# A change to a kernel

A Trainium2 kernel in raw Bass. Each change is traced through the code before it is run; then its result is given, and at the end why.

## The inputs

From the reference program:

~~~python
D_MODEL = 1024
BATCH = 1
SEQ = 256
DEPTH = 1
N_HEADS = 8
QK_NOPE_DIM = 64
QK_ROPE_DIM = 32
V_HEAD_DIM = 64
Q_LORA_RANK = 256
KV_LORA_RANK = 256
ROPE_THETA = 10000.0
ATTN_WIDTH = N_HEADS * V_HEAD_DIM
Q_BLOCK = 128
FOURIER_GROUPS = 8
FOURIER_GROUP_DIM = 64
FOURIER_WIDTH = FOURIER_GROUPS * FOURIER_GROUP_DIM
N_BRANCHES = 2
N_EXPERT_GROUPS = 4
EXPERTS_PER_GROUP = 8
N_EXPERTS = N_EXPERT_GROUPS * EXPERTS_PER_GROUP
TOP_K_INNER = 2
D_EXPERT = 256
N_ADA = 6
EPS = 1e-6
IN_SIZES = (Q_LORA_RANK, KV_LORA_RANK, QK_ROPE_DIM, FOURIER_WIDTH, N_BRANCHES * D_MODEL)
IN_SPLITS = tuple(int(v) for v in np.cumsum(IN_SIZES)[:-1])
IN_COLS = int(sum(IN_SIZES))
DEPTH_2 = 2
GRID_W = 64
CTX_LEN = 256
HEAD_DIM = 64
NA_HEADS = D_MODEL // 2 // HEAD_DIM
NA_WIN_ROWS = 8
NA_WIN_COLS = 16
DIFF_HEAD_DIM = 64
DIFF_V_DIM = 2 * DIFF_HEAD_DIM
DIFF_HEADS = D_MODEL // 2 // DIFF_V_DIM
NA_WIDTH = NA_HEADS * HEAD_DIM
DIFF_QK_WIDTH = DIFF_HEADS * 2 * DIFF_HEAD_DIM
N_MOD = 9
def setup_inputs(seed=0):
    out = dict(first_inputs(seed))
    for name, value in second_inputs(seed + 1).items():
        if name != "x":
            out[name + "_2"] = value
    return out
def setup_inputs(seed=0):
    import zlib
    import numpy as np
    out = dict(_drawn_inputs(seed))
    spreads = {}
    factors = {'g_norm_mix': 8.0,
     'g_q_lat': 8.0,
     'g_kv_lat': 8.0,
     'b_gates': 8.0,
     'g_norm_ffn': 2.821,
     'b_router_group': 6.133,
     'b_router_expert': 8.0,
     'na_rpb_2': 6.134}
    for name, (base, spread) in spreads.items():
        noise = np.random.default_rng([zlib.crc32(name.encode()), seed]).standard_normal(out[name].shape)
        drawn = base * np.exp(spread * noise) if base else spread * noise
        out[name] = __import__('jax').numpy.asarray(drawn.astype(out[name].dtype))
    for name, factor in factors.items():
        out[name] = (out[name] * factor).astype(out[name].dtype)
    return out
~~~

## The kernel

This version passes the check below. Parts that the changes do not touch are left out, as marked.

~~~python
import concourse.bass as bass
from concourse import mybir
from contextlib import ExitStack
import numpy as np
P = 128
D = 1024
KD = D // P
S = 256
TB = S // P
EPS = 1e-6
H1, NOPE, ROPE, VD = 8, 64, 32, 64
QKD = NOPE + ROPE
LORA = 256
KL = LORA // P
NG, NE8 = 4, 8
NEXP = NG * NE8
FU = 256
D_FF = 2816
FF_UNITS = D_FF // FU
NA_H, DF_H, HD = 8, 4, 64
NKT = 2 * TB
GRID = 64
LAM_INIT = 0.2
NEG = -1e30
PAGE = 2048
SLOTS = 3
UNIT_PAGES = 3
MSLOTS = 2
ADA, FIN, MOD0, MOD1 = 0, 48, 64, 136
NMOD = 208
_o = 0
VCOL = {}
# ... lines 33 to 36 left out
NVEC = _o
# ... lines 38 to 45 left out
NPAGES = _n
MOD_AT, _n = {}, 0
for _name, _c in (("first", 8), ("gates", 13), ("moe", NEXP), ("ctx_ff", FF_UNITS), ("ff00", FF_UNITS),
                  ("mixer", 1), ("ff01", FF_UNITS), ("ff10", FF_UNITS), ("cin", 6)):
    MOD_AT[_name] = _n
    _n += _c
NMODP = _n
assert 2 * NMODP == NMOD
MOE_ADA = (FIN + 16) // 2 - MOD_AT["moe"]
MOE_CTX = MOE_ADA + 10
assert 2 * (MOD_AT["moe"] + MOE_CTX - 1) >= MOD0 + 16
def build(nc, pages, mpages, acts, vecs, mbias, small):
    f32, f32r, bf16, i32 = mybir.dt.float32, mybir.dt.float32r, mybir.dt.bfloat16, mybir.dt.int32
    ALU, ACT, AX = mybir.AluOpType, mybir.ActivationFunctionType, mybir.AxisListType
    ctx = ExitStack()
    with ctx:
        def sb(name, shape, dt=f32):
            return ctx.enter_context(nc.sbuf_tensor(name, shape, dt))
        sems = {}
        def sem(name):
            if name not in sems:
                sems[name] = ctx.enter_context(nc.semaphore(name))
            return sems[name]
        raw = sb("raw", [P, SLOTS, PAGE])
        WH = sb("WH", [P, SLOTS, PAGE], f32r)
        WL = sb("WL", [P, SLOTS, PAGE], f32r)
        mraw = sb("mraw", [P, MSLOTS, PAGE])
        MACC = sb("MACC", [P, 2, 2, FU])
        HT = sb("HT", [P, KD, S])
        CT = sb("CT", [P, KD, S])
        YH = sb("YH", [P, KD, S], f32r)
        YL = sb("YL", [P, KD, S], f32r)
        YCH = sb("YCH", [P, KD, S], f32r)
        YCL = sb("YCL", [P, KD, S], f32r)
        XR = sb("XR", [P, KD, S])
        RT = sb("RT", [P, 2 * S])
        NA_ = sb("NA_", [P, KD])
        HG = sb("HG", [P, KD])
        MODT = sb("MODT", [P, NMOD, 2])
        MB = sb("MB", [P, NMOD, 2])
        V = sb("V", [P, NVEC])
        CA = sb("CA", [P, KD, 3])
        EPSC = sb("EPSC", [P, 1])
        ONES = sb("ONES", [P, P])
        ZW = sb("ZW", [P, P], bf16)
        SIL = sb("SIL", [P, 2, S])
        HH = sb("HH", [P, 2, S], f32r)
        HL = sb("HL", [P, 2, S], f32r)
        IDENT = sb("IDENT", [P, P])
        ROTB = sb("ROTB", [P, P])
        WRT = sb("WRT", [P, KD, NG + NEXP])
        BRT = sb("BRT", [P, NG + NEXP])
        REV = sb("REV", [P, NE8])
        INVF = sb("INVF", [QKD, 1])
        CTf = CT[:].rearrange("p k t -> p (k t)")
        DFTS = CTf[:, 0:1024].rearrange("p (t c n) -> p t c n", t=TB, c=2)
        DFTD = CTf[:, 1024:1280].rearrange("p (c n) -> p c n", c=2)
        WKR = CTf[:, 1280:1536].rearrange("p (k n) -> p k n", k=KD)
        ROTA = CTf[0:QKD, 1536:1536 + QKD]
        BTN = 5
        BT0 = CTf[:, 0:BTN * 6 * GRID].rearrange("p (h r c) -> p h r c", h=BTN, r=6)
        MASK = sb("MASK", [P, GRID])
        LAMT = sb("LAMT", [P, 8])
        ST = sb("ST", [P, 32])
        R = sb("R", [P, 11008])
        def reg(off, *dims, parts=P):
            n = int(np.prod(dims))
            v = R[0:parts, off:off + n]
            names = "abcd"[:len(dims)]
            if len(dims) == 1:
                return v
            return v.rearrange(f"p ({' '.join(names)}) -> p {' '.join(names)}",
                               **{names[i]: dims[i] for i in range(1, len(dims))})
        G = reg(0, 16, S)
        QK = reg(4096, 9, S, parts=QKD)
        POSI = reg(4096, S, parts=QKD).bitcast(i32)
        ANG = reg(4352, 2, S, parts=QKD)
        AK = reg(4864, 2, S, parts=QKD)
        U2 = reg(4096, TB, 2, 512)
        KH = reg(6400, H1, S, parts=QKD)
        QL = reg(6400, 4, S)
        V1 = reg(8448, TB, H1 * VD)
        FT = reg(9472, 4, S)
        LAMV = reg(9472, 4, HD)
        CSA = reg(10496, 2, S, parts=QKD)
        P1 = XR[:, 0:4, :].rearrange("p (a b) t -> p a b t", a=2)
        PT1 = XR[:, 4:8, :].rearrange("p (a b) t -> p a b t", a=2)
        RW = reg(4096, 8, 80)
        COMBT = reg(4096 + 640, S, parts=NEXP)
        CMASK = reg(4096 + 896, S, parts=NEXP)
        QA = reg(0, 4, S)
        KA = reg(1024, 4, 2 * S)
        VA = reg(3072, NKT, 512)
# ... lines 139 to 141 left out
        CSB = reg(10368, 2, S)
        MG = XR[:, 4:8, :]
        CG = reg(0, KD, S)
        UU = reg(2048, KD, S + 2)
        VV = reg(4112, KD, S)
        BV = reg(6160, KD, S)
        def bias_of(h):
            return BT0[:, h, :, :] if h < BTN else BT1[:, h - BTN, :, :]
        PS = [ctx.enter_context(nc.psum_tensor(f"bank{b}", [P, 512], f32)) for b in range(8)]
        ACC, GU, MODB, MISC = (0, 1, 2, 3), (4, 5), 6, 7
        slot = [sem(f"page_in_{i}") for i in range(SLOTS)]
        mslot = [sem(f"mod_page_in_{i}") for i in range(MSLOTS)]
        s_hi = sem("page_hi")
        s_lo = sem("page_lo")
        s_page = sem("page_used")
        s_macc = sem("mod_summed")
        s_modp = sem("mod_product")
        s_tile = sem("tile_done")
        s_fa = sem("act_read_tile")
        s_fd = sem("dve_read_tile")
        s_modev = sem("mod_taken")
        s_hid = sem("hid_done")
        s_hx = sem("hid_step")
        s_mx = sem("mod_step")
        s_silu = sem("silu_done")
        s_sq = sem("norm_squares")
        s_rt, s_ri, s_xr, s_yf, s_y = (sem("norm_root"), sem("norm_coef"), sem("norm_scaled"), sem("norm_result"),
                                         sem("norm_split"))
        s_ac, s_dc = sem("act_chain"), sem("dve_chain")
# ... lines 171 to 191 left out
        PA = PAGE_AT
        def sums(name, page):
            tile(name, 4, ACC, "dve", page=lambda i: page if i == 3 else None)
# ... lines 195 to 238 left out
        NA_N = NA_H * TB
# ... lines 240 to 253 left out
        DF_N = DF_H * TB
# ... lines 255 to 278 left out
        prev_free, last = {}, {}
# ... lines 280 to 283 left out
        def bank(name, i=0):
            return PS[tiles[name, i][0]]
        def opened(pe, name, i=0):
            if prev_free[name, i] is not None:
                pe.wait_ge(*prev_free[name, i])
            return bank(name, i)
        def filled(eng, name, i=0):
            eng.wait_ge(*tiles[name, i][1])
            return bank(name, i)
        OPERANDS = {"y": (YH, YL), "yc": (YCH, YCL)}
        NORMS = [
# ... lines 295 to 307 left out
        NCH = 4
        SPLITS = [sum(1 for x in NORMS[:n] if x[1] in OPERANDS) for n in range(len(NORMS) + 1)]
        N_SMALL, N_MID = 12, 4
        PASSES, _u = {}, 0
        for name, n, src, routed, acc, parts in (
                ("moe", NEXP, "y", True, "acc_moe", ((MOE_ADA, (0,)), (MOE_CTX - MOE_ADA, (1, 2)), (NEXP - MOE_CTX, (1, 2)))),
                ("ctx_ff", FF_UNITS, "yc", False, "acc_ctx", ((2, (1,)), (FF_UNITS - 2, (1,)))),
                ("ff00", FF_UNITS, "y", False, "acc_00", ((2, (1,)), (FF_UNITS - 2, (1,)))),
                ("ff01", FF_UNITS, "y", False, "acc_01", ((FF_UNITS, (1,)),)),
                ("ff10", FF_UNITS, "y", False, "acc_10", ((FF_UNITS, (1,)),)),
# ... lines 318 to 337 left out
        def _(sp):
            def page(p, i=0):
                if p >= SLOTS:
                    sp.wait_ge(s_lo, i * 2 * UNIT_PAGES + (p + 1 - SLOTS))
                sp.dma_start(raw[:, p % SLOTS, :], pages[i * 2 * UNIT_PAGES + p]).then_inc(slot[p % SLOTS], 16)
            def mod_page(m, i=0):
                if m >= MSLOTS:
                    sp.wait_ge(s_macc, i * 2 + (m + 1 - MSLOTS))
                sp.dma_start(mraw[:, m % MSLOTS, :], mpages[i * 2 + m]).then_inc(mslot[m % MSLOTS], 16)
            for m in range(MOD_AT["gates"]):
                mod_page(m)
# ... lines 349 to 372 left out
                    def unit(u, i, vectors, name=name):
                        for q in range(UNIT_PAGES):
                            page(PA[name] + UNIT_PAGES * u + q, i)
                        if vectors:
                            mod_page(MOD_AT[name] + u, i)
                    units(sp, PASSES[name][6], unit)
        @block.gpsimd
        def _(pool):
            def rest(p, i=0):
                pool.wait_ge(s_hi, i * SLOTS + (p + 1))
                nc.gpsimd.tensor_tensor(WL[:, p % SLOTS, :], raw[:, p % SLOTS, :], WH[:, p % SLOTS, :].bitcast(f32),
                                        ALU.subtract).then_inc(s_lo, 1)
            with pool.Fori(0, NPAGES // SLOTS) as i:
                for q in range(SLOTS):
                    rest(q, i)
            for p in range(NPAGES // SLOTS * SLOTS, NPAGES):
                rest(p)
        @block.tensor
        def _(pe):
            mm = nc.tensor.matmul
            def mm3(out, w, x, start, stop):
                mm(out, w[0], x[0], start=start, stop=False, skip_group_check=True)
                mm(out, w[0], x[1], start=False, stop=False, skip_group_check=True)
                return mm(out, w[1], x[0], start=False, stop=stop, skip_group_check=True)
            def mm3x(out, x, w, start, stop):
                mm(out, x[0], w[0], start=start, stop=False, skip_group_check=True)
                mm(out, x[1], w[0], start=False, stop=False, skip_group_check=True)
                return mm(out, x[0], w[1], start=False, stop=stop, skip_group_check=True)
            def arrived(p, i=0):
                pe.wait_ge(s_lo, i * 2 * UNIT_PAGES + (p + 1))
                return WH[:, p % SLOTS, :], WL[:, p % SLOTS, :]
            def shaped(pair, pattern, **sizes):
                return [x.rearrange(pattern, **sizes) for x in pair]
            def mod_product(m, i=0, nv=1):
                pe.wait_ge(s_macc, i * 2 + (m + 1))
                if m:
                    pe.wait_ge(s_modev, i * 2 + m)
                for b in range(2):
                    for vi in range(nv):
                        last = mm(PS[MODB][:, 2 * b + vi:2 * b + vi + 1], MACC[:, m % 2, vi, b * P:(b + 1) * P],
                                  ONES[:, 0:1], start=True, stop=True, skip_group_check=True)
                last.then_inc(s_modp, 1)
            def norm(n):
                ps = opened(pe, f"ss{n}")
                for k in range(KD):
                    if k % 2 == 0:
                        pe.wait_ge(s_sq, NCH * n + k // 2 + 1)
                    last = mm(ps[:, 0:S], ONES[:], XR[:, k, :], start=(k == 0), stop=(k == KD - 1))
                last.then_inc(s_tile, 1)
            def y_ready(n, k=KD - 1):
                pe.wait_ge(s_y, NCH * SPLITS[n] + k // 2 + 1)
            def linear(p, ps, x, ready=None, k_tiles=KD, wcol=FU, off=0, inc=True):
                w = shaped([a[:, 0:k_tiles * wcol] for a in arrived(p)], "p (k n) -> p k n", k=k_tiles)
                for b in range(2):
                    c = off + b * P
                    for k in range(k_tiles):
                        if ready is not None and b == 0 and k % 2 == 0:
                            ready(k)
                        last = mm3(ps[:, b * S:(b + 1) * S], [a[:, k, c:c + P] for a in w], [a[:, k, :] for a in x],
                                   k == 0, k == k_tiles - 1)
                if inc:
                    last.then_inc(s_page, 1)
                return last
            Y, YC = (YH, YL), (YCH, YCL)
# ... lines 437 to 465 left out
                    def down(b, j):
                        return mm3(PS[ACC[b // 2]][:, (b % 2) * S:(b % 2 + 1) * S],
                                   [a[:, j, b * P:(b + 1) * P] for a in w], (HH[:, j, :], HL[:, j, :]), False, True)
# ... lines 469 to 483 left out
            def before(name):
                last_read.clear()
                for b in range(8):
                    last_read[b] = None
                for key in order:
                    if key[0] == name:
                        break
                    if key[0] != "ss2":
                        last_read[tiles[key][0]] = tiles[key][2]
            pe.wait_ge(sem("ones"), 1)
            for m in range(MOD_AT["gates"]):
                mod_product(m)
            norm(0)
            linear(PA["win_q"], opened(pe, "q"), Y, ready=lambda k: y_ready(0, k))
            linear(PA["win_kv"], opened(pe, "kv"), Y)
            pe.wait_ge(sem("in_small"), 16 * N_SMALL)
            pe.wait_ge(s_yf, NCH)
            ps = opened(pe, "kr")
            for k in range(KD):
                last = mm(ps[NOPE:QKD, 0:S], WKR[:, k, :], XR[:, k, :], start=(k == 0), stop=(k == KD - 1))
            last.then_inc(s_tile, 1)
            for q in range(2):
# ... lines 506 to 508 left out
            for t in range(2):
                for k in range(KL):
                    last = mm(ps[:, t * S:(t + 1) * S], ONES[:], XR[:, t * KL + k, :], start=(k == 0), stop=(k == KL - 1))
            last.then_inc(s_tile, 1)
            m = MOD_AT["gates"]
# ... lines 514 to 551 left out
            for t in range(5):
                n = 512 if t < 4 else S
                ps = opened(pe, "rot", t)
                mm(ps[0:QKD, 0:n], ROTA[:], QKf[:, t * 512:t * 512 + n], start=True, stop=True).then_inc(s_tile, 1)
            mod_product(m)
            def scores1(h):
                ps = opened(pe, f"s{h}")
                if h == 0:
                    pe.wait_ge(sem("rope1"), 1)
                for qb in range(TB):
                    last = mm(ps[:, qb * S:(qb + 1) * S], QK[:, h, qb * P:(qb + 1) * P], KH[:, h, :],
                              start=True, stop=True)
                last.then_inc(s_tile, 1)
            def turn1(h):
                ps = opened(pe, f"pt{h}")
                pe.wait_ge(sem("pn1"), h + 1)
                for kb in range(TB):
                    for qb in range(TB):
                        last = nc.tensor.transpose(ps[:, kb * S + qb * P:kb * S + (qb + 1) * P],
                                                   P1[:, h % 2, qb, kb * P:(kb + 1) * P], IDENT[:])
                last.then_inc(s_tile, 1)
            def pv1(h):
                if h % 2 == 0:
                    opened(pe, f"o{h // 2}")
                ps = bank(f"o{h // 2}")
                pe.wait_ge(sem("pt1"), h + 1)
                o = VD * (h % 2)
                for kb in range(TB):
                    last = mm(ps[o:o + VD, 0:S], V1[:, kb, h * VD:(h + 1) * VD], PT1[:, h % 2, kb, :],
                              start=(kb == 0), stop=(kb == TB - 1), skip_group_check=True)
                return last
# ... lines 583 to 619 left out
            norm(1)
            pe.wait_ge(s_yf, 2 * NCH)
            ps = opened(pe, "rt")
            for t in range(TB):
# ... lines 624 to 632 left out
            def context_norm():
                norm(2)
                pe.wait_ge(*tiles["ss2", 0][2])
# ... lines 636 to 646 left out
            def keys(nm, base):
                for q in range(2):
                    for c, x in ((0, Y), (1, YC)):
                        linear(base + q, opened(pe, f"{nm}{q}", c), x, inc=(c == 1))
            def values(nm, base):
                for q in range(2):
                    w = shaped(arrived(base + q), "p (k n) -> p k n", k=KD)
                    for c, x in ((0, Y), (1, YC)):
                        ps = opened(pe, f"{nm}{q}", c)
                        for t in range(TB):
                            for k in range(KD):
                                last = mm3x(ps[:, t * S:(t + 1) * S], [a[:, k, t * P:(t + 1) * P] for a in x],
                                            [a[:, k, :] for a in w], k == 0, k == KD - 1)
                    last.then_inc(s_page, 1)
            values("va", PA["proj_a"] + 2)
            for q in range(2):
                linear(PA["proj_a"] + 4 + q, opened(pe, "qa", q), Y)
            def turn2(name, semn, a, src):
                ps = opened(pe, name)
                pe.wait_ge(sem(semn), a + 1)
                for kt in range(NKT):
                    last = nc.tensor.transpose(ps[:, kt * P:(kt + 1) * P], src[:, kt * P:(kt + 1) * P], IDENT[:])
                last.then_inc(s_tile, 1)
            for a in range(NA_N + 1):
                if a < NA_N:
# ... lines 672 to 677 left out
                    mm(ps[:, :], QA[o:o + HD, h // 2, qb * P:(qb + 1) * P], KA[o:o + HD, h // 2, :],
                       start=True, stop=True).then_inc(s_tile, 1)
                if a >= 1:
                    b = a - 1
# ... lines 682 to 706 left out
            for a in range(DF_N + 1):
                if a < DF_N:
# ... lines 709 to 711 left out
                    for mp in range(2):
                        o = HD * mp
                        ps = opened(pe, f"sd{2 * a + mp}")
                        mm(ps[:, :], QA[o:o + HD, h, qb * P:(qb + 1) * P], KA[o:o + HD, h, :],
                           start=True, stop=True).then_inc(s_tile, 1)
                if a >= 1:
                    b = a - 1
# ... lines 719 to 727 left out
            for t in range(2):
                ps = opened(pe, "sssub", t)
                pe.wait_ge(sem("sub_sq"), t + 1)
                mm(ps[:, :], ONES[:], XR[:, 2 * t:2 * t + 2, :].rearrange("p a t -> p (a t)"),
                   start=True, stop=True).then_inc(s_tile, 1)
            for q in range(4):
                ps = opened(pe, "aout", q)
# ... lines 735 to 758 left out
        def _(act):
            f = nc.scalar.activation
            chain = [0]
            def link(ins):
                chain[0] += 1
                ins.then_inc(s_ac, 1)
                act.wait_ge(s_ac, chain[0])
            def free(ins, name, i=0):
                assert tiles[name, i][2][0] is s_fa or tiles[name, i][2][0] == s_fa
                ins.then_inc(s_fa, 1)
            def norm(n, src_ready=None):
                norm_squares(n, src_ready)
                norm_result(n)
            def norm_squares(n, src_ready=None):
                src = NORMS[n][0]
                if n:
                    act.wait_ge(s_yf, NCH * n)
                    act.wait_ge(s_y, NCH * SPLITS[n])
                for c in range(NCH):
                    if src_ready is not None:
                        src_ready(c)
                    f(XR[:, 2 * c:2 * c + 2, :], src[:, 2 * c:2 * c + 2, :], ACT.Square).then_inc(s_sq, 1)
            def norm_result(n):
                src, dst, _, _, sc, sh, vi = NORMS[n]
                ps = filled(act, f"ss{n}")
                free(f(RT[:, 0:S], ps[:, 0:S], ACT.Sqrt, bias=EPSC[:, 0:1], scale=1.0 / D), f"ss{n}")
                out = HT if dst == "h" else XR
                for c in range(NCH):
                    act.wait_ge(s_xr, NCH * n + c + 1)
                    for k in (2 * c, 2 * c + 1):
                        if sh is None:
                            last = f(out[:, k, :], XR[:, k, :], ACT.Copy, scale=NA_[:, k:k + 1])
                        else:
                            last = f(out[:, k, :], XR[:, k, :], ACT.Identity, scale=NA_[:, k:k + 1],
                                     bias=MODT[:, sh + k, vi:vi + 1])
                    last.then_inc(s_yf, 1)
            def split(p, i=0):
                if p >= SLOTS:
                    act.wait_ge(s_page, i * 2 * UNIT_PAGES + (p + 1 - SLOTS))
                act.wait_ge(slot[p % SLOTS], i * (2 * UNIT_PAGES // SLOTS * 16) + 16 * (p // SLOTS + 1))
                f(WH[:, p % SLOTS, :], raw[:, p % SLOTS, :], ACT.Copy).then_inc(s_hi, 1)
            at = [0]
            def after(p):
                while at[0] <= min(p + SLOTS, NPAGES - 1):
                    split(at[0])
                    at[0] += 1
            def ff_pass(name, between=()):
                p0, u0, n, src, routed, acc, parts = PASSES[name]
                assert at[0] == p0 + SLOTS
                def unit(u, i, vectors):
                    p = p0 + UNIT_PAGES * u
                    for j in range(2):
                        act.wait_ge(s_page, i * 2 * UNIT_PAGES + (p + j + 1))
                        f(SIL[:, j, :], PS[GU[j]][:, 0:S], ACT.Silu).then_inc(s_silu, 1)
                        if p + j + SLOTS < NPAGES:
                            split(p + j + SLOTS, i)
                    if p + 2 + SLOTS < NPAGES:
                        split(p + 2 + SLOTS, i)
                units(act, parts, unit, between)
                at[0] = p0 + UNIT_PAGES * n + SLOTS
            def soft_exp(out, ps, bias, total):
                return f(out, ps, ACT.Exp, bias=bias, accum_out=total)
            for dst, src, s_in in ((V[:], vecs, "in_vecs"), (HT[:], acts[0], "in_x"), (MB[:], mbias, "in_mb")):
                act.dma_start(dst, src).then_inc(sem(s_in), 16)
            act.wait_ge(sem("in_vecs"), 16)
            f(CA[:].rearrange("p k v -> p v k"), V[:, VCOL["c"]:VCOL["c"] + 24].rearrange("p (v k) -> p v k", v=3),
              ACT.Silu).then_inc(sem("silu_c"), 1)
            for dst, src, s_in in ((POSI, small["pos"].partition_broadcast(QKD), "in_small"),
                                   (INVF[:], small["invf"], "in_small"), (WKR, small["wkr"], "in_small"),
                                   (ROTA, small["rota"], "in_small"), (IDENT[:], small["ident"], "in_small"),
                                   (DFTD, small["dftd"], "in_small"), (DFTS, small["dfts"], "in_small"),
                                   (WRT[:], small["wrt"], "in_small"),
                                   (BRT[:], small["brt"].partition_broadcast(P), "in_small"),
                                   (MASK[:], small["mask"], "in_small"),
                                   (REV[:], small["rev"].partition_broadcast(P), "in_small"),
                                   (LAMV, small["lam"].partition_broadcast(P), "in_small")):
                act.dma_start(dst, src).then_inc(sem(s_in), 16)
            act.wait_ge(sem("eps"), 1)
            act.wait_ge(sem("in_x"), 16)
            norm_squares(0)
            after(-1)
            norm_result(0)
            ps = filled(act, "q")
            free(f(QL[:, 0:KL, :], ps[:, :].rearrange("p (a t) -> p a t", a=2), ACT.Copy), "q")
            after(PA["win_q"])
            ps = filled(act, "kv")
            free(f(QL[:, KL:2 * KL, :], ps[:, :].rearrange("p (a t) -> p a t", a=2), ACT.Copy), "kv")
            after(PA["win_kv"])
            ps = filled(act, "kr")
            free(f(QK[NOPE:QKD, 8, :], ps[NOPE:QKD, 0:S], ACT.Copy), "kr")
            act.wait_ge(s_fa, tiles["kv", 0][2][1])
            act.wait_ge(s_y, NCH)
            f(XR[:, 0:4, :], QL, ACT.Square).then_inc(sem("lat_sq"), 1)
            ps = filled(act, "sslat")
            free(f(RT[:, :], ps[:, :], ACT.Sqrt, bias=EPSC[:, 0:1], scale=1.0 / LORA), "sslat")
            after(PA["win_f"])
            after(PA["win_f"] + 1)
# ... lines 856 to 873 left out
            def exp1(h):
                act.wait_ge(sem("mx1"), h + 1)
                ps = bank(f"s{h}")
                for qb in range(TB):
                    c = 4 * (h % 2) + qb
                    last = soft_exp(P1[:, h % 2, qb, :], ps[:, qb * S:(qb + 1) * S], ST[:, c:c + 1], ST[:, c + 2:c + 3])
                last.then_inc(sem("exp1"), 1)
            def copy1(h):
                ps = filled(act, f"pt{h}")
                f(PT1[:, h % 2, :, :], ps[:, :].rearrange("p (a t) -> p a t", a=2), ACT.Copy).then_inc(sem("pt1"), 1)
            for h in range(H1 + 1):
                if h < H1:
# ... lines 886 to 890 left out
            def residual_chunk(name, page=None):
                def wait(c):
                    act.wait_ge(s_fd, tiles[name, c][2][1])
                    if page is not None and c < NCH - 1:
                        after(page + c)
                return wait
# ... lines 897 to 904 left out
            def context_squares():
                act.wait_ge(sem("in_ctx"), 16)
                norm_squares(2)
# ... lines 908 to 914 left out
            for dst, src in ((BT0, small["bt"][:, 0:BTN]), (BT1, small["bt"][:, BTN:]), (CSB, small["csb"]),
                             (ROTB[:], small["rotb"])):
                act.dma_start(dst, src).then_inc(sem("in_mid"), 16)
            def two(ps):
                return ps[:, :].rearrange("p (a t) -> p a t", a=2)
            def queries(kind, base):
                for q in range(2):
                    free(f(QA[:, 2 * q:2 * q + 2, :], two(filled(act, f"q{kind}", q)), ACT.Copy, scale=HD ** -0.5),
                         f"q{kind}", q)
                    after(base + q)
            def key_half(nm, i, q, c):
                free(f(KA[:, 2 * q:2 * q + 2, c * S:(c + 1) * S], two(filled(act, nm, i)), ACT.Copy), nm, i)
# ... lines 927 to 967 left out
            for t in range(2):
                act.wait_ge(s_fd, tiles[f"od{2 * t + 1}", 0][2][1])
                if t == 0:
                    act.wait_ge(sem("na_split"), 1)
                f(XR[:, 2 * t:2 * t + 2, :], MG[:, 2 * t:2 * t + 2, :], ACT.Square).then_inc(sem("sub_sq"), 1)
            for t in range(2):
                ps = filled(act, "sssub", t)
# ... lines 975 to 992 left out
            norm(11, residual_chunk("acc_11"))
            act.wait_ge(s_yf, NCH * 12)
            act.dma_start(small["out"], XR[:]).then_inc(sem("stored"), 16)
            act.wait_ge(sem("stored"), 16)
        @block.vector
        def _(dve):
            v = nc.vector
            chain = [0]
            def link(ins):
                chain[0] += 1
                ins.then_inc(s_dc, 1)
                dve.wait_ge(s_dc, chain[0])
            def free(ins, name, i=0):
                assert tiles[name, i][2][0] == s_fd
                ins.then_inc(s_fd, 1)
            def vec(name, k, n=1):
                return V[:, VCOL[name] + k:VCOL[name] + k + n]
            def two(ps):
                return ps[:, :].rearrange("p (a t) -> p a t", a=2)
            def mod_sum(m, vectors, i=0):
                w = mraw[:, m % 2, :].rearrange("p (k n) -> p k n", k=KD)
                dve.wait_ge(mslot[m % 2], i * 16 + 16 * (m // 2 + 1))
                for k in range(KD):
                    if k:
                        dve.wait_ge(s_mx, i * 2 * (KD - 1) + ((KD - 1) * m + k))
                    for slot_v, vi in enumerate(vectors):
                        out, c = MACC[:, m % 2, slot_v, :], CA[:, k, vi:vi + 1]
                        if k == 0:
                            last = v.tensor_scalar(out, w[:, k, :], c, None, ALU.mult)
                        else:
                            last = v.scalar_tensor_tensor(out=out, in0=w[:, k, :], scalar=c, in1=out,
                                                          op0=ALU.mult, op1=ALU.add)
                    last.then_inc(s_mx if k < KD - 1 else s_macc, 1)
            def mod_take(m, i=0, nv=1):
                dve.wait_ge(s_modp, i * 2 + (m + 1))
                cols = (lambda x: x[:, bass.ds(i * 4 + 2 * m, 2), 0:nv]) if not isinstance(i, int) else \
                    (lambda x: x[:, 2 * m:2 * m + 2, 0:nv])
                v.tensor_tensor(cols(MODT), PS[MODB][:, 0:4].rearrange("p (b v) -> p b v", v=2)[:, :, 0:nv], cols(MB),
                                ALU.add).then_inc(s_modev, 1)
            def mod_step(m, vectors=(1,), i=0):
                mod_sum(m, vectors, i)
                mod_take(m - 1, i, len(vectors))
            def norm(n):
                src, dst, gname, goff, sc, sh, vi = NORMS[n]
                if n:
                    dve.wait_ge(s_yf, NCH * n)
                if sc is None:
                    v.tensor_copy(NA_[:], vec(gname, goff, KD)).then_inc(sem("norm_gain"), 1)
                else:
                    v.scalar_tensor_tensor(out=NA_[:], in0=MODT[:, sc:sc + KD, vi], scalar=1.0,
                                           in1=vec(gname, goff, KD), op0=ALU.add, op1=ALU.mult)\
                        .then_inc(sem("norm_gain"), 1)
                dve.wait_ge(sem("norm_gain"), n + 1)
                dve.wait_ge(*tiles[f"ss{n}", 0][2])
                v.reciprocal(RT[:, 0:S], RT[:, 0:S]).then_inc(s_ri, 1)
                dve.wait_ge(s_ri, n + 1)
                for c in range(NCH + 2):
                    if c < NCH:
                        v.tensor_tensor(XR[:, 2 * c:2 * c + 2, :], src[:, 2 * c:2 * c + 2, :],
                                        RT[:, 0:S].unsqueeze(1).broadcast_to([P, 2, S]), ALU.mult).then_inc(s_xr, 1)
                    if c >= 2 and dst in OPERANDS:
                        dve.wait_ge(s_yf, NCH * n + c - 1)
                        k = slice(2 * c - 4, 2 * c - 2)
                        split(XR[:, k, :], OPERANDS[dst], k).then_inc(s_y, 1)
            def split(x, pair, k):
                link(v.tensor_copy(pair[0][:, k, :], x))
                return v.tensor_tensor(pair[1][:, k, :], x, pair[0][:, k, :].bitcast(f32), ALU.subtract)
            def residual(name, coef):
                dst, col = coef
                for q in range(4):
                    ps = filled(dve, name, q)
                    for b in range(2):
                        k = 2 * q + b
                        last = v.scalar_tensor_tensor(out=dst[:, k, :], in0=ps[:, b * S:(b + 1) * S], scalar=col(k),
                                                      in1=dst[:, k, :], op0=ALU.mult, op1=ALU.add)
                    free(last, name, q)
            def modcol(c, vi=0):
                return lambda k: MODT[:, c + k, vi:vi + 1]
            def half_gate(c, vi=0):
                link(v.tensor_scalar(HG[:], MODT[:, c:c + KD, vi], 0.5, None, ALU.mult))
                return lambda k: HG[:, k:k + 1]
            def ff_pass(name, between=()):
# ... lines 1075 to 1077 left out
                def mask(e):
                    v.tensor_scalar(CMASK, COMBT, IDENT[0:NEXP, bass.ds(e, 1)], None, ALU.mult)\
                        .then_inc(sem("cmask"), 1)
                if routed:
                    mask(0)
                def unit(u, i, vectors):
                    U = u0 + u
                    for j in range(2):
                        done = [hx0 + steps * (2 * u + j)]
                        def step(ins):
                            done[0] += 1
                            ins.then_inc(s_hx, 1)
                            dve.wait_ge(s_hx, i * 4 * steps + done[0])
# ... lines 1091 to 1099 left out
                    if vectors:
                        mod_step(MOD_AT[name] + u, vectors, i)
                units(dve, parts, unit, between)
                hx[0] += steps * 2 * n
            hx = [0]
            v.memset(EPSC[:], EPS).then_inc(sem("eps"), 1)
            v.memset(ZW[:], 0.0)
            v.memset(SIL[:, 0, :], 0.0).then_inc(s_hid, 1)
            v.memset(SIL[:, 1, :], 0.0).then_inc(s_hid, 1)
            v.memset(MACC[:], 0.0)
            v.memset(ONES[:], 1.0).then_inc(sem("ones"), 1)
            dve.wait_ge(sem("ones"), 1)
            dve.wait_ge(sem("in_mb"), 16)
            dve.wait_ge(sem("in_vecs"), 16)
            dve.wait_ge(sem("silu_c"), 1)
            mod_sum(0, (0,))
            for m in range(1, MOD_AT["gates"]):
                mod_step(m, (0,))
            mod_take(MOD_AT["gates"] - 1)
            dve.wait_ge(s_modev, MOD_AT["gates"])
            norm(0)
            dve.wait_ge(sem("in_small"), 16 * N_SMALL)
            for t in range(2):
                link(v.tensor_tensor(LAMV[:, 2 * t, :], LAMV[:, 2 * t, :], LAMV[:, 2 * t + 1, :], ALU.mult))
            v.tensor_reduce(LAMT[:, 0:2], LAMV[:, 0:4:2, :], AX.X, ALU.add).then_inc(sem("lam_dot"), 1)
            link(v.tensor_copy(AK[:, 0, :], POSI))
            link(v.tensor_scalar(ANG[:, 0, :], AK[:, 0, :], INVF[:, 0:1], None, ALU.mult))
            link(v.tensor_copy(ANG[:, 1, :], ANG[:, 0, :]))
            MAGIC = 1.5 * 2.0 ** 23
            link(v.tensor_scalar(AK[:, 0, :], ANG[:, 0, :], 1.0 / (2.0 * np.pi), 0.25, ALU.mult, ALU.add))
# ... lines 1130 to 1143 left out
            PI = float(np.nextafter(np.float32(np.pi), np.float32(0)))
# ... lines 1145 to 1150 left out
            for half in range(2):
# ... lines 1152 to 1156 left out
                k = slice(2 * half, 2 * half + 2)
                split(QL[:, k, :], OPERANDS["yc"], k).then_inc(sem("lat_n"), 1)
            m = MOD_AT["gates"]
            mod_sum(m, (0,))
# ... lines 1161 to 1186 left out
            mod_step(MOD_AT["moe"] - 1, (0,))
            v.tensor_copy(KH[NOPE:QKD, :, :], QK[NOPE:QKD, 8:9, :].broadcast_to([ROPE, H1, S])).then_inc(sem("rope1"), 1)
            def max1(h):
                ps = filled(dve, f"s{h}")
                c = 4 * (h % 2)
                v.tensor_reduce(ST[:, c:c + 2], two(ps), AX.X, ALU.max, negate=True).then_inc(sem("mx1"), 1)
            def norm1(h):
                c = 4 * (h % 2)
                dve.wait_ge(sem("exp1"), h + 1)
                link(v.reciprocal(ST[:, c + 2:c + 4], ST[:, c + 2:c + 4]))
                v.tensor_tensor(P1[:, h % 2, :, :], P1[:, h % 2, :, :],
                                ST[:, c + 2:c + 4].unsqueeze(2).broadcast_to([P, TB, S]), ALU.mult)\
                    .then_inc(sem("pn1"), 1)
# ... lines 1200 to 1226 left out
            for q in range(4):
                dve.wait_ge(*tiles["brf", q][2])
                k = slice(2 * q, 2 * q + 2)
                link(v.tensor_tensor(G[:, k, :], G[:, k, :], G[:, 8 + 2 * q:10 + 2 * q, :], ALU.add))
                split(G[:, k, :], OPERANDS["yc"], k).then_inc(sem("merged"), 1)
            dve.wait_ge(s_modev, MOD_AT["moe"] - 1)
            residual("wout", (HT, modcol(ADA + 16)))
            norm(1)
            LG = RW[:, 0, 0:2 * 36].rearrange("p (t n) -> p t n", t=TB)
            def rw(i, *dims, off=0):
                n = int(np.prod(dims))
                a = RW[:, i, off:off + n]
                if len(dims) == 2:
                    return a.rearrange("p (a b) -> p a b", a=dims[0])
                if len(dims) == 3:
                    return a.rearrange("p (a b c) -> p a b c", a=dims[0], b=dims[1])
                return a
            def over(x, n):
                return x.unsqueeze(2).broadcast_to([P, TB, n])
# ... lines 1246 to 1319 left out
            def maxa(a):
                h, qb = a // TB, a % TB
                ps = filled(dve, f"sa{a}")
                c = 4 * (a % 2)
                link(v.tensor_tensor(ps[:, 0:S].rearrange("p (r c) -> p r c", c=GRID),
                                     ps[:, 0:S].rearrange("p (r c) -> p r c", c=GRID),
                                     bias_of(h)[:, 2 - 2 * qb:6 - 2 * qb, :], ALU.add))
                v.tensor_reduce(ST[:, c:c + 1], ps[:, :], AX.X, ALU.max, negate=True).then_inc(sem("mx2"), 1)
            def norma(a):
                c = 4 * (a % 2)
                dve.wait_ge(sem("exp2"), a + 1)
                link(v.reciprocal(ST[:, c + 2:c + 3], ST[:, c + 2:c + 3]))
                v.tensor_scalar(P2[:, a % 2, 0, :], P2[:, a % 2, 0, :], ST[:, c + 2:c + 3], None, ALU.mult)\
                    .then_inc(sem("pn2"), 1)
# ... lines 1334 to 1353 left out
            v.memset(ST[:, 31:32], 0.0).then_inc(sem("rope2"), 1)
            split(XR[:, 0:4, :], OPERANDS["y"], slice(0, 4)).then_inc(sem("na_split"), 1)
            def maxd(a):
                for mp in range(2):
                    ps = filled(dve, f"sd{2 * a + mp}")
                    c = 4 * (a % 2) + mp
                    v.tensor_reduce(ST[:, c:c + 1], ps[:, :], AX.X, ALU.max, negate=True).then_inc(sem("mx3"), 1)
            def normd(a):
                c = 4 * (a % 2)
                dve.wait_ge(sem("exp3"), 2 * a + 2)
                link(v.reciprocal(ST[:, c + 2:c + 4], ST[:, c + 2:c + 4]))
                link(v.tensor_tensor(ST[:, c + 3:c + 4], ST[:, c + 3:c + 4], LAMT[:, 4:5], ALU.mult))
                link(v.tensor_scalar(P2[:, a % 2, 1, :], P2[:, a % 2, 1, :], ST[:, c + 3:c + 4], None, ALU.mult))
                v.scalar_tensor_tensor(out=P2[:, a % 2, 0, :], in0=P2[:, a % 2, 0, :], scalar=ST[:, c + 2:c + 3],
                                       in1=P2[:, a % 2, 1, :], op0=ALU.mult, op1=ALU.subtract)\
                    .then_inc(sem("pn3"), 1)
# ... lines 1370 to 1378 left out
            for t in range(2):
# ... lines 1380 to 1382 left out
                link(v.scalar_tensor_tensor(out=MG[:, k, :], in0=MG[:, k, :], scalar=LAMT[:, 5:6], in1=two(RT),
                                            op0=ALU.mult, op1=ALU.mult))
                split(MG[:, k, :], OPERANDS["y"], slice(4 + 2 * t, 6 + 2 * t)).then_inc(sem("sub_norm"), 1)
            residual("aout", (HT, modcol(MOD0 + 40)))
            norm(7)
# ... lines 1388 to 1410 left out
            for q in range(4):
# ... lines 1412 to 1414 left out
                dve.wait_ge(*tiles["cb", q][2])
                split(BV[:, k, :], OPERANDS["yc"], k).then_inc(sem("bv_done"), 1)
                if q < 2:
                    mod_step(MOD_AT["cin"] + 4 + q)
# ... lines 1419 to 1425 left out
def _page_k(w):
    k, n = w.shape
    return w.reshape(k // P, P, n // FU, FU).transpose(2, 1, 0, 3).reshape(n // FU, P, PAGE)
def _ff_pages(g, u, d):
    n = g.shape[1] // FU
    gu = np.stack([g.reshape(KD, P, n, 2, P), u.reshape(KD, P, n, 2, P)], axis=4)
    gu = gu.transpose(2, 3, 1, 0, 4, 5).reshape(n, 2, P, PAGE)
    dn = d.reshape(n, 2, P, D).transpose(0, 2, 1, 3).reshape(n, 1, P, PAGE)
    return np.concatenate([gu, dn], axis=1)
def _cols(x):
    return np.ascontiguousarray(x, dtype=np.float32).reshape(-1, P).T
def kernel(**inputs):
# ... lines 1438 to 1440 left out
    pg = np.zeros((NPAGES, P, PAGE), np.float32)
    def put(name, x, at=0, width=PAGE):
        p = PAGE_AT[name] + at
        pg[p:p + len(x), :, 0:width] = x
# ... lines 1445 to 1458 left out
    def ff(name, units):
        put(name, units.reshape(-1, P, PAGE))
# ... lines 1461 to 1477 left out
    def tokens(x):
        return x.reshape(S, KD, P).transpose(2, 1, 0)
# ... lines 1480 to 1500 left out
    ang = np.tile(np.repeat(ang, 2, axis=1), (1, 2)).T.astype(np.float64)
# ... lines 1502 to 1508 left out
    norm = 1.0 / np.sqrt(S * 64.0)
# ... lines 1510 to 1522 left out
    mask = np.tile(np.where(ok, f32(0), f32(NEG)), (2, 1)).astype(f32)
# ... lines 1524 to 1533 left out
    ap = {k: nc.dram_tensor(f"in_{k}", v.shape, mybir.dt.from_np(v.dtype), kind="ExternalInput").ap()
          for k, v in arrays.items()}
    out = nc.dram_tensor("out_0", (P, KD, S), mybir.dt.float32, kind="ExternalOutput").ap()
# ... lines 1537 to 1541 left out
~~~

## The check

Each version is built for the chip and then run in the instruction-level simulator with its race detector on. The run must end, and the outputs must be finite and agree with the reference within bounds. A version can fail by a data race, a semaphore race, a deadlock, NaN or inf, wrong values, a read of memory that it has not written, or a refusal by the build. The simulator fills memory that was never written with NaN and refuses most reads of bytes that still belong to an earlier tile.

## Change 1, to the kernel above

~~~diff
--- before.py
+++ after.py
@@ -149,6 +149,7 @@
             return BT0[:, h, :, :] if h < BTN else BT1[:, h - BTN, :, :]
         PS = [ctx.enter_context(nc.psum_tensor(f"bank{b}", [P, 512], f32)) for b in range(8)]
         ACC, GU, MODB, MISC = (0, 1, 2, 3), (4, 5), 6, 7
+        ROWB = (4, 5)
         slot = [sem(f"page_in_{i}") for i in range(SLOTS)]
         mslot = [sem(f"mod_page_in_{i}") for i in range(MSLOTS)]
         s_hi = sem("page_hi")
@@ -156,6 +157,7 @@
         s_page = sem("page_used")
         s_macc = sem("mod_summed")
         s_modp = sem("mod_product")
+        s_row = sem("mod_row_copied")
         s_tile = sem("tile_done")
         s_fa = sem("act_read_tile")
         s_fd = sem("dve_read_tile")
@@ -412,6 +414,24 @@
                         last = mm(PS[MODB][:, 2 * b + vi:2 * b + vi + 1], MACC[:, m % 2, vi, b * P:(b + 1) * P],
                                   ONES[:, 0:1], start=True, stop=True, skip_group_check=True)
                 last.then_inc(s_modp, 1)
+            def row_sum(m):
+                if m == 0:
+                    pe.wait_ge(sem("silu_c"), 1)
+                pe.wait_ge(mslot[m % MSLOTS], 16 * (m // MSLOTS + 1))
+                if m >= 2:
+                    pe.wait_ge(s_row, m - 1)
+                w = mraw[:, m % MSLOTS, :].rearrange("p (k n) -> p k n", k=KD)
+                for k in range(KD):
+                    last = mm(PS[ROWB[m % 2]][0:1, 0:FU], CA[:, k, 0:1], w[:, k, :], start=(k == 0), stop=(k == KD - 1))
+                last.then_inc(s_macc, 1)
+            def row_product(m):
+                pe.wait_ge(s_row, m + 1)
+                if m:
+                    pe.wait_ge(s_modev, m)
+                for b in range(2):
+                    last = mm(PS[MODB][:, 2 * b:2 * b + 1], MACC[0:1, m % 2, 0, b * P:(b + 1) * P],
+                              ONES[0:1, 0:1], start=True, stop=True, skip_group_check=True)
+                last.then_inc(s_modp, 1)
             def norm(n):
                 ps = opened(pe, f"ss{n}")
                 for k in range(KD):
@@ -492,8 +512,12 @@
                         last_read[tiles[key][0]] = tiles[key][2]
             pe.wait_ge(sem("ones"), 1)
             for m in range(MOD_AT["gates"]):
-                mod_product(m)
-            norm(0)
+                row_sum(m)
+                if m:
+                    row_product(m - 1)
+                if m == 1:
+                    norm(0)
+            row_product(MOD_AT["gates"] - 1)
             linear(PA["win_q"], opened(pe, "q"), Y, ready=lambda k: y_ready(0, k))
             linear(PA["win_kv"], opened(pe, "kv"), Y)
             pe.wait_ge(sem("in_small"), 16 * N_SMALL)
@@ -779,9 +803,13 @@
                         src_ready(c)
                     f(XR[:, 2 * c:2 * c + 2, :], src[:, 2 * c:2 * c + 2, :], ACT.Square).then_inc(s_sq, 1)
             def norm_result(n):
-                src, dst, _, _, sc, sh, vi = NORMS[n]
+                norm_root(n)
+                norm_shift(n)
+            def norm_root(n):
                 ps = filled(act, f"ss{n}")
                 free(f(RT[:, 0:S], ps[:, 0:S], ACT.Sqrt, bias=EPSC[:, 0:1], scale=1.0 / D), f"ss{n}")
+            def norm_shift(n):
+                src, dst, _, _, sc, sh, vi = NORMS[n]
                 out = HT if dst == "h" else XR
                 for c in range(NCH):
                     act.wait_ge(s_xr, NCH * n + c + 1)
@@ -836,8 +864,20 @@
             act.wait_ge(sem("eps"), 1)
             act.wait_ge(sem("in_x"), 16)
             norm_squares(0)
+            act.wait_ge(sem("ones"), 1)
+            for m in range(MOD_AT["gates"]):
+                act.wait_ge(s_macc, m + 1)
+                if m >= 2:
+                    act.wait_ge(s_modp, m - 1)
+                f(MACC[0:1, m % 2, 0, :], PS[ROWB[m % 2]][0:1, 0:FU], ACT.Copy).then_inc(s_row, 1)
+                if m == 2:
+                    norm_root(0)
+                if m == MOD_AT["gates"] - 2:
+                    split(at[0])
+                    at[0] += 1
+            act.wait_ge(sem("norm_gain"), 1)
+            norm_shift(0)
             after(-1)
-            norm_result(0)
             ps = filled(act, "q")
             free(f(QL[:, 0:KL, :], ps[:, :].rearrange("p (a t) -> p a t", a=2), ACT.Copy), "q")
             after(PA["win_q"])
@@ -1014,7 +1054,7 @@
                 dve.wait_ge(mslot[m % 2], i * 16 + 16 * (m // 2 + 1))
                 for k in range(KD):
                     if k:
-                        dve.wait_ge(s_mx, i * 2 * (KD - 1) + ((KD - 1) * m + k))
+                        dve.wait_ge(s_mx, i * 2 * (KD - 1) + ((KD - 1) * (m - MOD_AT["gates"]) + k))
                     for slot_v, vi in enumerate(vectors):
                         out, c = MACC[:, m % 2, slot_v, :], CA[:, k, vi:vi + 1]
                         if k == 0:
@@ -1033,9 +1073,13 @@
                 mod_sum(m, vectors, i)
                 mod_take(m - 1, i, len(vectors))
             def norm(n):
-                src, dst, gname, goff, sc, sh, vi = NORMS[n]
                 if n:
                     dve.wait_ge(s_yf, NCH * n)
+                norm_gain(n)
+                norm_coef(n)
+                norm_split(n, NCH)
+            def norm_gain(n):
+                src, dst, gname, goff, sc, sh, vi = NORMS[n]
                 if sc is None:
                     v.tensor_copy(NA_[:], vec(gname, goff, KD)).then_inc(sem("norm_gain"), 1)
                 else:
@@ -1043,13 +1087,18 @@
                                            in1=vec(gname, goff, KD), op0=ALU.add, op1=ALU.mult)\
                         .then_inc(sem("norm_gain"), 1)
                 dve.wait_ge(sem("norm_gain"), n + 1)
+            def norm_coef(n):
                 dve.wait_ge(*tiles[f"ss{n}", 0][2])
                 v.reciprocal(RT[:, 0:S], RT[:, 0:S]).then_inc(s_ri, 1)
                 dve.wait_ge(s_ri, n + 1)
+            def norm_scaled(n, c):
+                v.tensor_tensor(XR[:, 2 * c:2 * c + 2, :], NORMS[n][0][:, 2 * c:2 * c + 2, :],
+                                RT[:, 0:S].unsqueeze(1).broadcast_to([P, 2, S]), ALU.mult).then_inc(s_xr, 1)
+            def norm_split(n, chunks):
+                dst = NORMS[n][1]
                 for c in range(NCH + 2):
-                    if c < NCH:
-                        v.tensor_tensor(XR[:, 2 * c:2 * c + 2, :], src[:, 2 * c:2 * c + 2, :],
-                                        RT[:, 0:S].unsqueeze(1).broadcast_to([P, 2, S]), ALU.mult).then_inc(s_xr, 1)
+                    if c < chunks:
+                        norm_scaled(n, c)
                     if c >= 2 and dst in OPERANDS:
                         dve.wait_ge(s_yf, NCH * n + c - 1)
                         k = slice(2 * c - 4, 2 * c - 2)
@@ -1112,12 +1161,14 @@
             dve.wait_ge(sem("in_mb"), 16)
             dve.wait_ge(sem("in_vecs"), 16)
             dve.wait_ge(sem("silu_c"), 1)
-            mod_sum(0, (0,))
-            for m in range(1, MOD_AT["gates"]):
-                mod_step(m, (0,))
-            mod_take(MOD_AT["gates"] - 1)
+            norm_coef(0)
+            for c in range(NCH):
+                norm_scaled(0, c)
+            for m in range(MOD_AT["gates"]):
+                mod_take(m)
             dve.wait_ge(s_modev, MOD_AT["gates"])
-            norm(0)
+            norm_gain(0)
+            norm_split(0, 0)
             dve.wait_ge(sem("in_small"), 16 * N_SMALL)
             for t in range(2):
                 link(v.tensor_tensor(LAMV[:, 2 * t, :], LAMV[:, 2 * t, :], LAMV[:, 2 * t + 1, :], ALU.mult))
~~~

### Trace

1. Hunks, in order.
- `ROWB = (4, 5)` names PSUM banks 4 and 5, the `GU` banks.
- New semaphore `s_row`.
- PE gains `row_sum(m)`: reads `CA` and `mraw`, writes `PS[4 or 5][0:1, 0:256]`, increments `s_macc`. It also gains `row_product(m)`: reads `MACC[0:1, ...]` and `ONES[0:1, 0:1]`, writes bank 6 columns 0 and 2, increments `s_modp`.
- The PE prologue interleaves these, with `norm(0)` moved to m == 1.
- ACT: `norm_result` becomes `norm_root` plus `norm_shift`. A copy loop writes `MACC[0:1, m % 2, 0, :]` and increments `s_row`; the root comes at m == 2, `split(0)` at m == 6, then a wait on `norm_gain`.
- DVE: the `s_mx` threshold subtracts `MOD_AT["gates"]` = 8. `norm` is cut into four helpers. The prologue does coefficient and scaling, eight `mod_take`s, gain, then split.

2. Arithmetic of the new sum. Before, `MACC[p, n]` held the sum over k of w[p,k,n]·c[p,k], and `mod_product` summed over p against ONES. Now lhsT is `CA[:, k, 0:1]` (K=128, M=1) and rhs is `w[:, k, :]` (K=128, N=256), so eight matmuls with `start=(k == 0)` give the complete sum in one row. `row_product` has lhsT `[1, 128]` and rhs `[1, 1]`, so output partition p is row[b·128+p]. Columns 2b = 0 and 2 are what `mod_take` reads with nv=1 through `"p (b v) -> p b v"`. The values match in exact terms.

3. Legality. N=256 fp32 is 1024 bytes, inside one 2 KiB bank. Operands start at partition 0, both sides are f32, and outputs go to PSUM. The Trainium skill's PSUM page lets ScalarE read PSUM, and the ACT copy writes SBUF in fp32. The row group closes with `stop=(k == KD - 1)` before another matmul enters that bank.

4. Inputs of `row_sum(0)`. Who wrote `CA`? ACT's Silu, whose increment is met by `pe.wait_ge(sem("silu_c"), 1)`. `mraw` is covered by `mslot[0] >= 16`; for m=7 it is `mslot[1] >= 64`, the fourth load in that slot. The SP side reloads a slot after `s_macc >= m - 1`, for m=2 the first `row_sum`. The increment rides on the final matmul, and the TensorE page says matmuls complete in program order, so all eight reads are over.

5. Banks 4 and 5. `row_sum(2)` rewrites bank 4: `pe.wait_ge(s_row, 1)` requires ACT copy 0. `row_sum(7)` rewrites bank 5 with `s_row >= 6`, which is copy 5. ACT copy m reads after `s_macc >= m + 1`. While ACT reads bank 4, PE may write bank 5, a different bank. Could a later tile in bank 4 or 5, opened with `prev_free` None, collide with a copy? `row_product(7)` waits `s_row >= 8`, so PE has seen every copy finish before `linear(PA["win_q"], ...)`. The exception is `ss0`, opened at m == 1; its bank is set in the left-out tile list, so it cannot be confirmed. Overlap with 4 or 5 is not shown by any printed line.

6. MACC. ACT's first write follows `act.wait_ge(sem("ones"), 1)`; the DVE memset of MACC precedes the ONES memset on a strict FIFO engine. FIFO order alone would be thin evidence for memory visibility, but the signal is carried by the later instruction after the MACC memset, and the Vector page says the next operation does not start until the pipe empties unless it is not held. Both memsets write SBUF and have no inputs. The MACC and ONES outputs start in quadrant 0, so that hold is not promised. The old DVE overwrite of MACC rested on the same increment as its completion signal; for the ACT row this remains an in-order completion dependency. Copy m=2 rewrites half 0 after `s_modp >= 1`, `row_product(0)`; copy 7 waits for 6, `row_product(5)`. Both halves are protected.

7. Bank 6. `row_product(1)` waits `s_modev >= 1`, so `mod_take(0)` has read; `mod_take(m)` waits `s_modp >= m + 1`. PE and DVE alternate through m=7.

8. Is there a cycle? PE issues sum0, sum1, product0, norm(0), sum2, product1, sum3, and so on. ACT does squares, copy0, copy1, copy2, root. Copy2 needs sum2 and product0, neither behind a DVE wait beyond `ones`. Root needs `ss0`, filled from squares already made. DVE stands in `norm_coef(0)` until root frees `ss0`, scales four chunks, then does `mod_take(0)`, which releases product1. Copy3 needs sum3 and product1, now free. At the end product7 needs copy7 and `s_modev >= 7`; copy7 needs sum7 and product5. All progress.

9. The early `split(0)` at m == 6 needs page 0. SP issues mod page 7 behind `s_macc >= 6`, met. Where it issues page 0 is left out. Mod pages 8 and 9 would need `s_macc` 7 and 8; sum7 needs only copy5 and product5, product6 coming later, so both arrive. Mod page 10 needs `s_macc >= 9`, a DVE sum after norm 0. In the before code, ACT ran `after(-1)` ahead of `norm_result(0)`, so pages 0 to 2 cannot stand behind that in a kernel that completed. No cycle. `after(-1)` then splits pages 1 and 2, leaving `at[0]` = 3.

10. Norm 0 data. `norm_scaled` overwrites the squares after `ss0` is freed, which follows PE's reads. Its RT read follows `s_ri >= 1`. `norm_shift` could previously infer NA_ from `s_xr`; scaling now comes before gain. The line `act.wait_ge(sem("norm_gain"), 1)` closes this, and gain itself follows `s_modev >= 8`, so MODT columns 0 to 15 are complete for ACT too. `norm_split(0, 0)` scales nothing and, at c=2 to 5, waits `s_yf` 1 to 4. `s_xr` totals 4, as norm 1 expects.

11. Handover to the old path. `mod_sum(8)` waits `mslot[0] >= 80`, and `s_mx` starts at zero: k=1 needs 7·0+1 = 1 and k=7 needs 7; m=9, k=1 needs 8. The loop step of 14 per i is unchanged. Its k=0 multiply overwrites all partitions of MACC half 0, last read by product6, which DVE has seen through `s_modp >= 8`. `s_macc` passes from PE (8 increments) to DVE; DVE's ninth follows `mod_take(7)`, hence product7, hence every PE increment. ACT's last wait on 8 precedes copy7, so no mixed increments can satisfy a wait wrongly. `mod_product(8)` waits `s_macc >= 9` and `s_modev >= 8`, both reachable.

12. Other `norm(n)` calls run gain, coefficient, four scalings with lagged splits, as before. The `tiles` order keeps `ss0` first on `s_tile` and `s_fa`, since the row sums touch neither.

13. Weighing: no printed line yields a fault. The riskiest new access is ACT's shift reading NA_ and MODT after early scaling, closed by the `norm_gain` wait; next is reuse of banks 4 and 5, closed by `s_row`. The remaining doubt is the unseen bank of `ss0`, and the MACC memset ordering against ACT. The forecast is that the version passes.

Verdict before the run: it passes the check (chance of passing: 85 in 100).

### Result

The version passed the check. It also gave the right result on a Trainium2 chip.

## Why change 1 passed

A near version deadlocked:

~~~text
DeadlockException: Deadlock detected!
simulate(): machine quiescent with 21 timeline(s) still parked — deadlock:
  core 0 I-10985: parked on SemWait { wait: SyncWait { sync_type: semaphore, id: 117, ant_name: Some("mod_step"), wait_mode: sem_ge_imm, wait_value: Some(57), wait_reg: None }, receive_overhead_ns: 7 }
  core 0 I-1346: parked on SemWait { wait: SyncWait { sync_type: semaphore, id: 108, ant_name: Some("mod_summed"), wait_mode: sem_ge_imm, wait_value: Some(9), wait_reg: None }, receive_overhead_ns: 12 }
[cut]
~~~

From that version to this one:

~~~diff
--- before.py
+++ after.py
@@ -1055,5 +1055,5 @@
                 for k in range(KD):
                     if k:
-                        dve.wait_ge(s_mx, i * 2 * (KD - 1) + ((KD - 1) * m + k))
+                        dve.wait_ge(s_mx, i * 2 * (KD - 1) + ((KD - 1) * (m - MOD_AT["gates"]) + k))
                     for slot_v, vi in enumerate(vectors):
                         out, c = MACC[:, m % 2, slot_v, :], CA[:, k, vi:vi + 1]
~~~

The easiest break was the handover at page 8. The old `mod_sum` raised `s_mx` seven times per page, since `last.then_inc(s_mx if k < KD - 1 else s_macc, 1)` gives the eighth step to `s_macc`. Pages 0 to 7 now go through `row_sum`, which raises only `s_macc`, so `s_mx` is still 0 when DVE starts page 8. The line that keeps it right subtracts `MOD_AT["gates"]`, which is 8: page 8 waits for 1 to 7, page 9 starts at 8.

The near version kept `(KD - 1) * m + k`. At m = 8, k = 1 that is 57, the message's `mod_step` value. Only the k = 0 step had run, so the count could reach only 1, with 56 increments removed. DVE parked there and never gave `s_macc` its ninth increment. The second printed wait, `mod_summed` at 9, fits PE in `mod_product(8)` and also SP in `mod_page(10)`, which both wait for that value; the message does not say which. The rule comes from the code and the message: a threshold must count increments that still exist.

The other handovers hold by printed waits: `s_row` guards the two row banks, `s_modp` the `MACC` halves, and `norm_gain` the early-scaled norm's coefficients. `s_macc` has eight PE increments, all before DVE's ninth, because `mod_take(7)` waits for `s_modp` at 8.

The trace in hindsight. The forecast was right. Step 11 decided it: it starts `s_mx` at zero and recounts page 8 as 1 to 7 and page 9 as 8, the very count the near version missed. Step 5 left the bank of `ss0` open and step 12 took the place of `ss0` in the tile order from left-out lines; step 9 also met SP lines left out. The simulator pass settles that these cause no race or deadlock there, and likewise the `MACC` memset order doubted in step 13. The separate chip run gave the right result, which shows no harm in that run but proves no ordering.

To carry over. When the first trips of a counted chain move to another engine, recount every semaphore the old trips raised, and check that the first remaining wait starts from the increments that still happen, including thresholds computed from the absolute page index.
